# A change to a kernel

A Trainium2 kernel in Tile for eight cores. Each change is traced through the code before it is run; then its result is given, and at the end why.

## The inputs

From the reference program:

~~~python
D_MODEL = 1024
BATCH = 1
SEQ = 256
DEPTH = 1
HEAD_DIM = D_MODEL // 16
N_FOX_HEADS = 8
N_MOBA_HEADS = 8
FOX_WIDTH = N_FOX_HEADS * HEAD_DIM
MOBA_WIDTH = N_MOBA_HEADS * HEAD_DIM
IN_COLS = 3 * FOX_WIDTH + N_FOX_HEADS + 3 * MOBA_WIDTH + 2 * D_MODEL
Q_BLOCK = 128
MOBA_BLOCK = 256
MOBA_TOPK = 3
MOBA_Q_CHUNK = 32
PEER_HEADS = 8
PEER_N_KEYS = 128
PEER_N_EXPERTS = PEER_N_KEYS * PEER_N_KEYS
PEER_TOPK = 16
PEER_QUERY_DIM = 256
PEER_HALF = PEER_QUERY_DIM // 2
PEER_TOKEN_CHUNK = 128
EPS = 1e-6
NEG = -1e30
kernel_name = "hybrid_fox_moba_peer_adaln_block"
_drawn_inputs = setup_float32
def setup_float32(seed: int = 0) -> dict:
    key = jax.random.key(0)
    ks = jax.random.split(key, 20)
    D = D_MODEL
    nrm = lambda k, shape, s: jax.random.normal(k, shape, jnp.float32) * s
    return {
        "x": nrm(ks[0], (BATCH, SEQ, D), 1.0),
        "c": nrm(ks[1], (BATCH, D), 1.0),
        "w_ada": nrm(ks[2], (DEPTH, D, 6 * D), D ** -0.5),
        "b_ada": nrm(ks[3], (DEPTH, 6 * D), 0.02),
        "norm1_g": 1.0 + nrm(ks[4], (DEPTH, D), 0.05),
        "w_in": nrm(ks[5], (DEPTH, D, IN_COLS), D ** -0.5),
        "b_fgate": jnp.linspace(1.0, 4.0, N_FOX_HEADS, dtype=jnp.float32)[None, :] + nrm(ks[6], (DEPTH, N_FOX_HEADS), 0.1),
        "fox_q_g": 1.0 + nrm(ks[7], (DEPTH, HEAD_DIM), 0.05),
        "fox_k_g": 1.0 + nrm(ks[8], (DEPTH, HEAD_DIM), 0.05),
        "moba_q_g": 1.0 + nrm(ks[9], (DEPTH, HEAD_DIM), 0.05),
        "moba_k_g": 1.0 + nrm(ks[10], (DEPTH, HEAD_DIM), 0.05),
        "w_up_fox": nrm(ks[11], (DEPTH, FOX_WIDTH, D), FOX_WIDTH ** -0.5),
        "w_up_moba": nrm(ks[12], (DEPTH, MOBA_WIDTH, D), MOBA_WIDTH ** -0.5),
        "w_out": nrm(ks[13], (DEPTH, D, D), D ** -0.5),
        "norm2_g": 1.0 + nrm(ks[14], (DEPTH, D), 0.05),
        "w_peer_q": nrm(ks[15], (DEPTH, D, PEER_HEADS * PEER_QUERY_DIM), D ** -0.5),
        "peer_sub_keys": nrm(ks[16], (DEPTH, PEER_HEADS, 2, PEER_N_KEYS, PEER_HALF), PEER_HALF ** -0.5),
        "peer_u": nrm(ks[17], (DEPTH, PEER_N_EXPERTS, D), D ** -0.5),
        "peer_v": nrm(ks[18], (DEPTH, PEER_N_EXPERTS, D), (PEER_HEADS * PEER_TOPK) ** -0.5),
    }
def setup_float32(seed=0):
    import zlib
    import numpy as np
    out = dict(_drawn_inputs(seed))
    spreads = {}
    factors = {'b_ada': 3.555,
     'norm1_g': 3.81,
     'fox_q_g': 8.0,
     'fox_k_g': 8.0,
     'moba_q_g': 8.0,
     'moba_k_g': 8.0,
     'norm2_g': 7.963}
    for name, (base, spread) in spreads.items():
        noise = np.random.default_rng([zlib.crc32(name.encode()), seed]).standard_normal(out[name].shape)
        drawn = base * np.exp(spread * noise) if base else spread * noise
        out[name] = jnp.asarray(drawn.astype(out[name].dtype))
    for name, factor in factors.items():
        out[name] = (out[name] * factor).astype(out[name].dtype)
    return out
def setup_inputs():
    return {k: jnp.asarray(v).astype(jnp.bfloat16) for k, v in setup_float32(0).items()}
~~~

## The kernel

This version passes the check below.

~~~python
import concourse.bass as bass
from concourse import mybir
F32 = mybir.dt.float32
BF = mybir.dt.bfloat16
U32 = mybir.dt.uint32
AL = mybir.AluOpType
ACT = mybir.ActivationFunctionType
AX = mybir.AxisListType
GROUPS = [list(range(8))]
ALL = ("core_a", "core_b", "hbm")
def input_shard_spec():
    return {
        "c": (None, ALL),
        "w_ada": (None, ALL, None),
        "w_up_fox": (None, None, ALL),
        "w_up_moba": (None, None, ALL),
        "w_out": (None, ALL, None),
        "b_fgate": (None, ALL),
        "w_peer_q": (None, None, ALL),
        "peer_sub_keys": (None, ALL, None, None, None),
        "peer_u": (None, ALL, None),
        "peer_v": (None, ALL, None),
    }
def kernel(tc, ins, outs):
    nc = tc.nc
    P = nc.gpsimd
    def dep(later, earlier, sync=True):
        cls = mybir.DependencyClass.Sync if sync else mybir.DependencyClass.NoSync
        tc.add_manual_dep(later.ins, earlier.ins.name, mybir.DependencyInfo(cls, mybir.DependencyReason.DATA),
                          reason="order")
    class InOrder:
        def __init__(self, engine):
            self.engine, self.last = engine, None
        def __getattr__(self, name):
            f = getattr(self.engine, name)
            if name in ("partition_id", "dma_start"):
                return f
            def call(*a, **k):
                i = f(*a, **k)
                if self.last is not None:
                    dep(i, self.last, sync=False)
                self.last = i
                return i
            return call
    V, S, T = InOrder(nc.vector), InOrder(nc.scalar), InOrder(nc.tensor)
    mm = T.matmul
    def exchange(dst, src, pat, kind):
        with tc.collective(replica_groups=GROUPS, shared_outs=[dst], sems=1) as cc:
            (r,) = cc.sems
            inc = cc.remote_dma_broadcast_einops(dst, src, remote_sem=r, **{kind: pat})
            cc.wait_inc(r, inc, acquire=[dst])
    def gather(dst, src):
        exchange(dst, src, "R p f -> S p R f", "repeat")
    def alltoall(dst, src):
        exchange(dst, src, "R p S f -> S p R f", "rearrange")
    with tc.sbuf_pool(name="sb", bufs=1) as sb, tc.psum_pool(name="ps", bufs=6) as psp, \
            tc.psum_pool(name="pr", bufs=2) as psr:
        shared = {"wa2": "s2", "wt": "s2", "wa1": "s3", "gs0": "s3", "xr": "s4", "gs1": "s4",
                  "junk": "s5", "h2": "s5", "hh": "s6", "oa0": "s6", "hl": "s7", "oa1": "s7", "wg": "s8", "ob0": "s8",
                  "wi": "s9", "ob1": "s9", "ya": "s10", "y0_s": "s10", "xo_s": "s11", "y0_r": "s11"}
        def tile(name, shape, dt=F32):
            return sb.tile(shape, dt, name=name, tag=shared.get(name, name))
        def bank(name, dt=F32, pool=psp):
            n = 512 if dt == F32 else 1024
            return pool.tile([128, n], dt, name=name, tag="bank")
        last_act = [S.preload_act_table_set("natural_log_exp_and_others")]
        def act(*a, **k):
            i = S.activation(*a, **k)
            dep(i, last_act[0], sync=False)
            return i
        def switch(name, prev):
            i = S.preload_act_table_set(name)
            dep(i, prev, sync=False)
            last_act[0] = i
            return i
        win = ins["w_in"][0]
        last_load = []
        def load(out, in_, after=None):
            i = nc.sync.dma_start(out=out, in_=in_)
            if last_load:
                dep(i, last_load[-1], sync=False)
            last_load.append(i)
            if after is not None:
                dep(i, after)
            return i
        cc_ = tile("cc", [128, 1], BF)
        S.dma_start(out=cc_[:], in_=ins["c"][0].rearrange("(p o) -> p o", o=1))
        vec = tile("vec", [64, 128], BF)
        S.dma_start(out=vec[0:8, :], in_=ins["norm1_g"][0].rearrange("(k p) -> k p", p=128))
        S.dma_start(out=vec[8:16, :], in_=ins["norm2_g"][0].rearrange("(k p) -> k p", p=128))
        S.dma_start(out=vec[16:64, :], in_=ins["b_ada"][0].rearrange("(k p) -> k p", p=128))
        brow = tile("brow", [128, 1], BF)
        V.memset(brow[:], 0.0)
        xr = tile("xr", [128, 2, 1024], BF)
        load(xr[:, 0], ins["x"][0, 0:128])
        wa1 = tile("wa1", [128, 2048], BF)
        load(wa1[:], ins["w_ada"][0, :, 0:2048])
        load(xr[:, 1], ins["x"][0, 128:256])
        pid = nc.sync.partition_id()
        pidv = V.partition_id()
        wi = tile("wi", [128, 8, 385], BF)
        def load_wi(j, o, after=None):
            return load(wi[:, :, j * 64:(j + 1) * 64],
                        win[:, bass.ds(pid * 64 + o, 64)].rearrange("(k p) c -> p k c", p=128), after)
        for j, o in enumerate((0, 1544)):
            load_wi(j, o)
        ones_w = tile("ones_w", [128, 256], BF)
        V.memset(ones_w[:], 1.0)
        def warm(n):
            pw_ = bank("warm", pool=psr)
            for i in range(n):
                mm(pw_[:, 0:256], ones_w[:, 0:128], ones_w[:], start=True, stop=True)
        warm(18)
        ones_b = tile("ones_b", [128, 128], BF)
        ident = tile("ident", [128, 128], BF)
        V.memset(ones_b[:], 1.0)
        P.affine_select(out=ident[:], in_=ones_b[:], pattern=[[1, 128]], base=0, channel_multiplier=-1,
                        compare_op=AL.is_equal, fill=0.0)
        gvec = tile("gvec", [2, 128], BF)
        slopes = tile("slopes", [128, 8])
        for r in range(8):
            P.memset(slopes[:, r:r + 1], 8.0 * 2.0 ** -(r + 1))
        alib = tile("alib", [128, 256], BF)
        kpos = tile("kpos", [1, 256])
        P.iota(kpos[:], pattern=[[1, 256]], base=0, channel_multiplier=0, allow_small_or_imprecise_dtypes=True)
        P.memset(alib[:], 0.0)
        eps = tile("eps", [128, 1])
        V.memset(eps[:], 1e-6)
        bones = tile("bones", [128, 128])
        V.memset(bones[:], 0.0)
        V.memset(bones[0:64, 0:64], 1.0)
        V.memset(bones[64:128, 64:128], 1.0)
        V.tensor_scalar(alib[0:1, :], kpos[:], slopes[0:1, bass.ds(pidv, 1)], None, AL.mult)
        ones_f = tile("ones_f", [128, 128])
        P.memset(ones_f[:], 1.0)
        identf = tile("identf", [128, 128])
        P.affine_select(out=identf[:], in_=ones_f[:], pattern=[[1, 128]], base=0, channel_multiplier=-1,
                        compare_op=AL.is_equal, fill=0.0)
        tri = tile("tri", [128, 256])
        P.memset(tri[:, 128:256], 1.0)
        P.affine_select(out=tri[:, 0:128], in_=ones_f[:], pattern=[[1, 128]], base=0, channel_multiplier=-1,
                        compare_op=AL.is_ge, fill=0.0)
        negm = tile("negm", [128, 128], BF)
        zer = tile("zer", [128, 128])
        P.memset(zer[:], 0.0)
        P.affine_select(out=negm[:], in_=zer[:], pattern=[[-1, 128]], base=0, channel_multiplier=1,
                        compare_op=AL.is_ge, fill=-1e30)
        iota = tile("iota", [128, 128, 16], BF)
        iok = tile("iok", [128, 16, 16], BF)
        P.iota(iota[:], pattern=[[1, 128], [0, 16]], base=0, channel_multiplier=0, allow_small_or_imprecise_dtypes=True)
        P.iota(iok[:], pattern=[[0, 16], [1, 16]], base=0, channel_multiplier=0, allow_small_or_imprecise_dtypes=True)
        ec = tile("ec", [128, 1])
        act(ec[:], cc_[:], ACT.Exp, scale=-1.0)
        V.tensor_scalar_add(ec[:], ec[:], 1.0)
        V.reciprocal(ec[:], ec[:])
        V.tensor_tensor(ec[:], ec[:], cc_[:], AL.mult)
        sc = tile("sc", [128, 2], BF)
        V.tensor_copy(sc[:, 0:1], ec[:])
        V.tensor_tensor(sc[:, 1:2], ec[:], sc[:, 0:1], AL.subtract)
        def modulation(name, w, n):
            pm = bank(f"pm{name}")
            for j in range(n):
                i_ = mm(pm[:, 2 * j:2 * j + 2], w[:, j * 128:(j + 1) * 128], sc[:], start=(j == 0), stop=(j == n - 1))
            mp = tile(f"mp{name}", [128, n])
            i_ = V.tensor_reduce(mp[:], pm[:, 0:2 * n].rearrange("p (j two) -> p j two", two=2), AX.X, AL.add)
            mg = tile(f"mg{name}", [128, 8, n])
            gather(mg[:], mp[:])
            return mg, i_
        def total(name, mg, n):
            m = tile(f"m{name}", [128, n])
            V.tensor_reduce(m[:], mg[:].rearrange("p r j -> p j r"), AX.X, AL.add)
            return m
        junk = tile("junk", [128, 1024], BF)
        rst = tile("rst", [128, 2])
        xn = []
        dgh = [tile(f"dgh{b}", [128, 128], BF) for b in range(2)]
        dgl = [tile(f"dgl{b}", [128, 128], BF) for b in range(2)]
        def rms(b):
            o = slice(b, b + 1)
            act(junk[:], xr[:, b], ACT.Square, accum_out=rst[:, o])
            act(rst[:, o], rst[:, o], ACT.Ln, scale=1.0 / 1024, bias=eps[:])
            act(rst[:, o], rst[:, o], ACT.Exp, scale=-0.5)
        def diagonal(b):
            o = slice(b, b + 1)
            V.tensor_scalar(dgh[b][:], ident[:], rst[:, o], None, AL.mult)
            V.scalar_tensor_tensor(dgl[b][:], ident[:], rst[:, o], dgh[b][:], AL.mult, AL.subtract)
        def scaled(b):
            for g in range(2):
                px = bank(f"px{b}{g}")
                for i in range(4):
                    k = 4 * g + i
                    for n_, dg in ((0, dgh[b]), (1, dgl[b])):
                        mm(px[:, i * 128:(i + 1) * 128], xr[:, b, k * 128:(k + 1) * 128], dg[:], start=(n_ == 0), stop=(n_ == 1))
                    xn.append(px[:, i * 128:(i + 1) * 128])
        rms(0)
        diagonal(0)
        ms1, mod_mm = modulation("1", wa1, 16)
        scaled(0)
        rms(1)
        pvt = bank("pvt", BF)
        T.transpose(pvt[:, 0:64], vec[0:64, :], ident[0:64, 0:64])
        vt = tile("vt", [128, 64])
        V.tensor_copy(vt[:], pvt[:, 0:64])
        bvt = vt[:, 16:64]
        warm(10)
        gg = tile("gg", [128, 1])
        def gains():
            pgt = bank("pgt", BF, pool=psr)
            T.transpose(pgt[:, 0:2], gvec[:], ident[0:2, 0:2])
            V.tensor_copy(gt[:], pgt[:, 0:2])
            V.tensor_tensor(gg[:], gt[:, 0:1], gt[:, 1:2], AL.mult)
        gt = tile("gt", [128, 2])
        load_wi(2, 512, after=mod_mm)
        for j, o in ((3, 2056), (4, 1024), (5, 2568)):
            load_wi(j, o)
        load(wi[:, :, 384:385], win[:, bass.ds(pid + 1536, 1)].rearrange("(k p) c -> p k c", p=128))
        for row, lo, nm in ((0, 0, "fox_q_g"), (0, 64, "moba_q_g"), (1, 0, "fox_k_g"), (1, 64, "moba_k_g")):
            load(out=gvec[row:row + 1, lo:lo + 64], in_=ins[nm][:, :])
        load(out=brow[0:1, :], in_=ins["b_fgate"][:, :])
        m1 = total("1", ms1, 16)
        a1 = tile("a1", [128, 8])
        sh1 = tile("sh1", [128, 8])
        bhl = tile("bhl", [128, 8, 2], BF)
        V.tensor_tensor(a1[:], m1[:, 8:16], bvt[:, 8:16], AL.add)
        V.tensor_tensor(sh1[:], m1[:, 0:8], bvt[:, 0:8], AL.add)
        V.scalar_tensor_tensor(a1[:], a1[:], 1.0, vt[:, 0:8], AL.add, AL.mult)
        V.tensor_copy(bhl[:, :, 0], sh1[:])
        V.tensor_scalar(dgh[1][:], ident[:], rst[:, 1:2], None, AL.mult)
        V.tensor_tensor(bhl[:, :, 1], sh1[:], bhl[:, :, 0], AL.subtract)
        V.scalar_tensor_tensor(dgl[1][:], ident[:], rst[:, 1:2], dgh[1][:], AL.mult, AL.subtract)
        scaled(1)
        hh = tile("hh", [128, 2, 8, 128], BF)
        hl = tile("hl", [128, 2, 8, 128], BF)
        def split(b, ks=(0, 4, 1, 5, 2, 6, 3, 7)):
            for k in ks:
                act(hh[:, b, k, :], xn[8 * b + k], ACT.Copy, scale=a1[:, k:k + 1])
                V.scalar_tensor_tensor(hl[:, b, k, :], xn[8 * b + k], a1[:, k:k + 1], hh[:, b, k, :], AL.mult, AL.subtract)
        split(0)
        uT = tile("uT", [128, 8, 2048], BF)
        wg = tile("wg", [128, 8, 2, 128], BF)
        for j in range(2):
            load(wg[:, :, j, :], win[:, bass.ds(pid * 128 + 3080 + j * 1024, 128)].rearrange("(k p) c -> p k c", p=128))
        wup = tile("wup", [128, 8, 128], BF)
        load(wup[0:64], ins["w_up_fox"][0].rearrange("(h p) c -> p h c", p=64))
        load(wup[64:128], ins["w_up_moba"][0].rearrange("(h p) c -> p h c", p=64))
        wo = tile("wo", [128, 1024], BF)
        load(wo[:], ins["w_out"][0])
        xw = tile("xw", [32, 1024], BF)
        for b in range(2):
            load(xw[b * 16:(b + 1) * 16, :], ins["x"][0, bass.ds(pid * 16 + b * 128, 16)])
        wa2 = tile("wa2", [128, 4096], BF)
        kr = tile("kr", [128, 2, 128], BF)
        wq = tile("wq", [128, 8, 256], BF)
        vv = tile("vv", [128, 16, 1024], BF)
        def load_v(i, after=None, src="peer_v"):
            return load(vv[:, 2 * i:2 * i + 2, :],
                        ins[src][0, i * 256:(i + 1) * 256, :].rearrange("(a p) d -> p a d", p=128), after)
        load(wa2[:], ins["w_ada"][0, :, 2048:6144])
        load_v(0, None, "peer_u")
        bcol = tile("bcol", [128, 3])
        fbias = tile("fbias", [128, 1])
        def qk_bias():
            pbias = bank("pbias", pool=psr)
            for j in range(2):
                for k in range(8):
                    mm(pbias[:, 2 * j:2 * j + 2], wi[:, k, j * 128:(j + 1) * 128], bhl[:, k, :],
                       start=(j == 0 and k == 0), stop=(j == 1 and k == 7))
            V.tensor_reduce(bcol[:, 0:2], pbias[:, 0:4].rearrange("p (j two) -> p j two", two=2), AX.X, AL.add)
        def value_bias():
            pvb = bank("pvb", pool=psr)
            for k in range(8):
                mm(pvb[:, 0:2], wi[:, k, 256:384], bhl[:, k, :], start=(k == 0), stop=False)
            for c in range(2):
                for k in range(8):
                    mm(pvb[:, 16:17], bhl[:, k, c:c + 1].to_broadcast([128, 128]), wi[:, k, 384:385], start=False, stop=False)
            mm(pvb[:, 16:17], ones_b[:], brow[:], start=False, stop=True)
            V.tensor_reduce(bcol[:, 2:3], pvb[:, 0:2], AX.X, AL.add)
            V.tensor_copy(fbias[:], pvb[:, 16:17])
        qkn = tile("qkn", [128, 2, 256])
        qkb = tile("qkb", [128, 2, 256])
        sqk = tile("sqk", [128, 2, 256])
        rqk = tile("rqk", [128, 2, 256])
        vs = tile("vs", [128, 2, 128], BF)
        fz = tile("fz", [128, 2])
        fa = tile("fa", [128, 2])
        lf = tile("lf", [128, 2])
        pz, pv = {}, {}
        def project_qk(b, between=()):
            between = dict(between)
            pz[b] = bank(f"pz{b}")
            for n, k in enumerate((0, 4, 1, 5, 2, 6, 3, 7)):
                for h_ in (hh, hl):
                    for j in range(2):
                        mm(pz[b][:, j * 128:(j + 1) * 128], wi[:, k, j * 128:(j + 1) * 128], h_[:, b, k, :],
                           start=(n == 0 and h_ is hh and j == 0), stop=(n == 7 and h_ is hl and j == 1))
                if n in between:
                    between[n]()
        def project_f(b):
            pv[b] = bank(f"pv{b}")
            for h_ in (hh, hl):
                for k in range(8):
                    mm(pv[b][:, 128:129], h_[:, b, k, :], wi[:, k, 384:385], start=(h_ is hh and k == 0), stop=(h_ is hl and k == 7))
        def project_v(b):
            for k in range(8):
                mm(pv[b][:, 0:128], hh[:, b, k, :], wi[:, k, 256:384], start=(k == 0), stop=(k == 7))
        def squares(b):
            for j in range(2):
                act(sqk[:, b, j * 128:(j + 1) * 128], pz[b][:, j * 128:(j + 1) * 128], ACT.Square, bias=bcol[:, j:j + 1])
            V.tensor_scalar(qkb[:, b, 0:128], pz[b][:, 0:128], bcol[:, 0:1], gg[:, 0:1], AL.add, AL.mult)
            V.tensor_scalar(qkb[:, b, 128:256], pz[b][:, 128:256], bcol[:, 1:2], None, AL.add)
        def normalise(b):
            pn = bank(f"pn{b}", pool=psr)
            mm(pn[:, 0:256], bones[:], sqk[:, b], start=True, stop=True)
            return pn
        def rsqrt(b, pn):
            act(rqk[:, b], pn[:, 0:256], ACT.Ln, scale=1.0 / 64, bias=eps[:])
            act(rqk[:, b], rqk[:, b], ACT.Exp, scale=-0.5)
        def scale_qk(b):
            V.tensor_tensor(qkn[:, b], qkb[:, b], rqk[:, b], AL.mult)
        def forget(b):
            o = slice(b, b + 1)
            V.tensor_tensor(fz[:, o], pv[b][:, 128:129], fbias[:], AL.add)
            V.scalar_tensor_tensor(fa[:, o], fz[:, o], -1.0, fz[:, o], AL.mult, AL.min)
            act(fa[:, o], fa[:, o], ACT.Exp)
            act(fa[:, o], fa[:, o], ACT.Ln, bias=1.0)
            V.tensor_scalar(fz[:, o], fz[:, o], 0.0, None, AL.min)
            V.tensor_tensor(lf[:, o], fa[:, o], fz[:, o], AL.subtract)
            V.tensor_scalar(lf[:, o], lf[:, o], 8.0, None, AL.mult)
        pb = tile("pb", [128, 2, 384], BF)
        pe = tile("pe", [128, 2, 384])
        pt = tile("pt", [128, 2, 384], BF)
        y_own = tile("y_own", [128, 2, 128], BF)
        ya = tile("ya", [128, 2, 8, 128], BF)
        rz = tile("rz", [128, 2, 2])
        pss = {}
        def scores(q):
            n = (128, 256)[q]
            pss[q] = [bank(f"s{q}{h}", pool=psp if q else psr)[:, 0:n] for h in range(2)]
            mm(pss[q][1], ones_b[:], alib[:, 0:n], start=True, stop=False)
            mm(pss[q][0], lf[:, 0:1].to_broadcast([128, 128]), tri[:, 0:n], start=True, stop=False)
            if q:
                mm(pss[q][0][:, 128:256], lf[:, 1:2].to_broadcast([128, 128]), tri[:, 0:128], start=False, stop=False)
            for h in range(2):
                mm(pss[q][h][:, n - 128:n], ident[:], negm[:], start=False, stop=False)
            for h in range(2):
                r_ = slice(64 * h, 64 * h + 64)
                for kb in range(q + 1):
                    mm(pss[q][h][:, kb * 128:(kb + 1) * 128], qkn[r_, q, 0:128], qkn[r_, kb, 128:256],
                       start=False, stop=(kb == q))
        def softmax(q):
            c0, n = ((0, 128), (128, 256))[q]
            mx = tile(f"mx{q}", [128, 2])
            nm = tile(f"nm{q}", [128, 2])
            zs = tile(f"zs{q}", [128, 2])
            for h in range(2):
                V.tensor_reduce(mx[:, h:h + 1], pss[q][h], AX.X, AL.max)
                V.tensor_scalar(nm[:, h:h + 1], mx[:, h:h + 1], -0.125, None, AL.mult)
                i_ = act(pe[:, h, c0:c0 + n], pss[q][h], ACT.Exp, scale=0.125, bias=nm[:, h:h + 1],
                         accum_out=zs[:, h:h + 1])
            for h in range(2):
                V.reciprocal(rz[:, q, h:h + 1], zs[:, h:h + 1])
                V.tensor_scalar(pb[:, h, c0:c0 + n], pe[:, h, c0:c0 + n], rz[:, q, h:h + 1], None, AL.mult)
            return i_
        def turn(q):
            c0, n = ((0, 128), (128, 256))[q]
            ptp = bank(f"ptp{q}", BF)
            ptv = ptp[:, 0:2 * n].rearrange("p (h c) -> p h c", h=2)
            for h in range(2):
                for c in range(0, n, 128):
                    T.transpose(ptv[:, h, c:c + 128], pb[:, h, c0 + c:c0 + c + 128], ident[:])
            V.tensor_copy(pt[:, :, c0:c0 + n], ptv)
        def values(q):
            c0 = (0, 128)[q]
            py = bank(f"py{q}")
            for h in range(2):
                r_ = slice(64 * h, 64 * h + 64)
                for kb in range(q + 1):
                    mm(py[r_, 0:128], vs[:, kb, r_], pt[:, h, c0 + kb * 128:c0 + (kb + 1) * 128],
                       start=(kb == 0), stop=(kb == q))
            i_ = V.tensor_scalar(y_own[:, q], py[:, 0:128], bcol[:, 2:3], None, AL.add)
            gather(ya[:, q], y_own[:, q])
            return i_
        put = {}
        def turn_u(e):
            put[e] = bank(f"ut{e}", BF)
            for k in range(8):
                T.transpose(put[e][:, k * 128:(k + 1) * 128], vv[:, e, k * 128:(k + 1) * 128], ident[:])
        def keep_u(e, copy):
            return copy(uT[:, :, e * 128:(e + 1) * 128], put[e][:].rearrange("p (k c) -> p k c", k=8))
        def transpose_u(e, copy=None):
            turn_u(e)
            return keep_u(e, copy or S.copy)
        sg = tile("sg", [128, 2, 256])
        gb = tile("gb", [128, 2])
        def gate_bias():
            pgb = bank("pgb")
            for j in range(2):
                for k in range(8):
                    mm(pgb[:, 2 * j:2 * j + 2], wg[:, k, j, :], bhl[:, k, :], start=(j == 0 and k == 0), stop=(j == 1 and k == 7))
            V.tensor_reduce(gb[:], pgb[:, 0:4].rearrange("p (j two) -> p j two", two=2), AX.X, AL.add)
        def gates(b):
            pg = bank(f"pg{b}")
            for j in range(2):
                for k in range(8):
                    mm(pg[:, j * 128:(j + 1) * 128], wg[:, k, j, :], hh[:, b, k, :], start=(j == 0 and k == 0),
                       stop=(j == 1 and k == 7))
            return pg
        def sigmoids(b, pg):
            for j in range(2):
                V.tensor_scalar(sg[:, b, j * 128:(j + 1) * 128], pg[:, j * 128:(j + 1) * 128], gb[:, j:j + 1], -40.0,
                                AL.add, AL.max)
            act(sg[:, b], sg[:, b], ACT.Exp, scale=-1.0)
            act(sg[:, b], sg[:, b], ACT.Ln, bias=1.0)
            return act(sg[:, b], sg[:, b], ACT.Exp, scale=-1.0)
        mxa = tile("mxa", [128, 2, 256])
        mix = tile("mix", [128, 2, 128], BF)
        xo_s = tile("xo_s", [128, 2, 8, 8, 16], BF)
        xo_r = tile("xo_r", [128, 2, 8, 128], BF)
        x2 = tile("x2", [128, 2, 8, 16])
        sq2 = tile("sq2", [128, 2, 8, 16], BF)
        rs2 = tile("rs2", [128, 2, 16])
        ms2_ = tile("ms2_", [128, 16])
        nw = tile("nw", [128, 16])
        xa2 = tile("xa2", [128, 2, 8, 16])
        h2o = tile("h2o", [128, 2, 8, 16], BF)
        h2 = tile("h2", [128, 2, 8, 128], BF)
        h2v = h2[:].rearrange("p b r (k t) -> p b k r t", k=8)
        def bc(ap):
            return ap.unsqueeze(2).to_broadcast([128, 8, 16])
        def sum_over_cores(name, rec):
            pr_ = bank(name)
            for r in range(8):
                i_ = mm(pr_[:, 0:128], ident[:], rec[:, r, :], start=(r == 0), stop=(r == 7))
            return pr_[:, 0:128], i_
        mix_done = []
        pus = {}
        def mixer_up(b):
            pus[b] = [bank(f"pu{b}{j}") for j in range(2)]
            for j in range(2):
                for h in range(8):
                    i_ = mm(pus[b][j][:, 0:128], wup[64 * j:64 * j + 64, h, :], ya[64 * j:64 * j + 64, b, h, :],
                            start=(h == 0), stop=(h == 7))
            return i_
        def mixer_gate(b):
            for j in range(2):
                V.tensor_tensor(mxa[:, b, j * 128:(j + 1) * 128], sg[:, b, j * 128:(j + 1) * 128], pus[b][j][:, 0:128], AL.mult)
            mix_done.append(V.tensor_tensor(mix[:, b], mxa[:, b, 0:128], mxa[:, b, 128:256], AL.add))
        def mixer_out(b):
            for g in range(2):
                po = bank(f"xo{b}{g}")
                for i in range(4):
                    d = 4 * g + i
                    mm(po[:, i * 128:(i + 1) * 128], wo[:, d * 128:(d + 1) * 128], mix[:, b], start=True, stop=True)
                i_ = (V.tensor_copy if g else S.copy)(xo_s[:, b, :, 4 * g:4 * g + 4, :].rearrange("p s i t -> p i s t"),
                                                      po[:].rearrange("p (i s t) -> p i s t", i=4, s=8))
            alltoall(xo_r[:, b], xo_s[:, b].rearrange("p s i t -> p s (i t)"))
            return i_
        def residual(b):
            red, first = sum_over_cores(f"xor{b}", xo_r[:, b])
            V.tensor_tensor(x2[:, b], red.rearrange("p (k t) -> p k t", k=8), bc(gate1), AL.mult)
            V.tensor_tensor(x2[:, b], x2[:, b], xo[:, b], AL.add)
            act(sq2[:, b], x2[:, b], ACT.Square)
            V.tensor_tensor(xa2[:, b], x2[:, b], bc(a2[:]), AL.mult)
            return first
        def second_norm(b, between=()):
            between = list(between)
            ps2 = bank(f"ssq2{b}")
            for k in range(8):
                mm(ps2[:, 0:16], ones_b[:], sq2[:, b, k, :], start=(k == 0), stop=(k == 7))
            r_ = rs2[:, b]
            if b == 0:
                act(r_, ps2[:, 0:16], ACT.Ln, scale=1.0 / 1024, bias=eps[:])
                act(r_, r_, ACT.Exp, scale=-0.5)
            else:
                steps = [lambda: V.tensor_scalar(ms2_[:], ps2[:, 0:16], 1.0 / 1024, 1e-6, AL.mult, AL.add),
                         lambda: V.tensor_scalar(nw[:].bitcast(U32), ms2_[:].bitcast(U32), 1, None, AL.logical_shift_right),
                         lambda: V.tensor_scalar(r_.bitcast(U32), nw[:].bitcast(U32), -1.0, float(0x5F3759DF), AL.mult, AL.add)]
                steps += [lambda: V.tensor_tensor(nw[:], r_, r_, AL.mult),
                          lambda: V.scalar_tensor_tensor(nw[:], nw[:], -0.5, ms2_[:], AL.mult, AL.mult),
                          lambda: V.scalar_tensor_tensor(r_, nw[:], 1.5, r_, AL.add, AL.mult)] * 2
                for step in steps:
                    step()
                    if between:
                        between.pop(0)()
            V.tensor_tensor(xa2[:, b], xa2[:, b], r_.unsqueeze(1).to_broadcast([128, 8, 16]), AL.mult)
            if between:
                between.pop(0)()
            done = V.tensor_tensor(h2o[:, b], xa2[:, b], bc(shift2), AL.add)
            gather(h2[:, b], h2o[:, b].rearrange("p k t -> p (k t)"))
            for step in between:
                step()
            return done
        xo = tile("xo", [128, 2, 8, 16])
        kT = tile("kT", [128, 256], BF)
        def own_tokens():
            pw = bank("pw", BF)
            for k in range(8):
                T.transpose(pw[:, k * 32:(k + 1) * 32], xw[:, k * 128:(k + 1) * 128], ident[0:32, 0:32])
            V.tensor_copy(xo[:].rearrange("p b k t -> p k b t"), pw[:, 0:256].rearrange("p (k b t) -> p k b t", k=8, b=2))
        def keys():
            pk_ = bank("pkt", BF)
            for a in range(2):
                T.transpose(pk_[:, a * 128:(a + 1) * 128], kr[:, a, :], ident[:])
            S.copy(kT[:], pk_[:, 0:256])
        qT = tile("qT", [128, 2, 256], BF)
        st = tile("st", [128, 2, 2, 16])
        it = tile("it", [128, 2, 2, 16], U32)
        itb = tile("itb", [128, 2, 2, 16], BF)
        tv = tile("tv", [128, 2, 16])
        tp = tile("tp", [128, 2, 16], U32)
        pkk = tile("pkk", [128, 2, 3, 16])
        cand = tile("cand", [128, 2, 16, 16])
        gz = tile("gz", [128, 2])
        nv = tile("nv", [128, 2])
        gx = tile("gx", [128, 2, 16])
        gd = tile("gd", [128, 2, 16])
        pab = tile("pab", [128, 2, 2, 16], U32)
        pabf = tile("pabf", [128, 2, 2, 16], BF)
        oh = tile("oh", [128, 2, 2, 16, 16], BF)
        pkT = tile("pkT", [16, 2, 3, 128], BF)
        pr = tile("pr", [128, 2, 3, 16], BF)
        q_done = {}
        pq = {}
        def query(b):
            pq[b] = bank(f"pqq{b}")
            for half in range(2):
                for k in range(8):
                    mm(pq[b][:, half * 128:(half + 1) * 128], wq[:, k, half * 128:(half + 1) * 128], h2v[:, b, k],
                       start=(k == 0), stop=(k == 7))
        def query_keep(b, copy):
            return copy(qT[:, :, b * 128:(b + 1) * 128], pq[b][:, 0:256].rearrange("p (h t) -> p h t", h=2))
        def query_scores(b):
            psc = bank(f"psc{b}", pool=psr)
            for half in range(2):
                mm(psc[:, half * 128:(half + 1) * 128], qT[:, half, b * 128:(b + 1) * 128],
                   kT[:, half * 128:(half + 1) * 128], start=True, stop=True)
            return psc
        def route(b, psc):
            route_top(b, psc)
            route_rest(b)
        wcs = {}
        def top_steps(b, psc):
            o = [psc[:, half * 128:(half + 1) * 128] for half in range(2)]
            w = [tile(f"w{b}{half}", [128, 128]) for half in range(2)]
            return [
                lambda: V.max(st[:, b, 0, 0:8], o[0]),
                lambda: V.max(st[:, b, 1, 0:8], o[1]),
                lambda: V.match_replace(w[0][:], st[:, b, 0, 0:8], o[0], -3e38),
                lambda: V.match_replace(w[1][:], st[:, b, 1, 0:8], o[1], -3e38),
                lambda: V.max(st[:, b, 0, 8:16], w[0][:]),
                lambda: V.max(st[:, b, 1, 8:16], w[1][:]),
                lambda: V.max_index(it[:, b, 0, 0:8], st[:, b, 0, 0:8], o[0]),
                lambda: V.tensor_tensor(cand[:, b], st[:, b, 0, :].unsqueeze(2).to_broadcast([128, 16, 16]),
                                        st[:, b, 1, :].unsqueeze(1).to_broadcast([128, 16, 16]), AL.add),
                lambda: V.max_index(it[:, b, 0, 8:16], st[:, b, 0, 8:16], w[0][:]),
                lambda: V.max_index(it[:, b, 1, 0:8], st[:, b, 1, 0:8], o[1]),
                lambda: V.max_index(it[:, b, 1, 8:16], st[:, b, 1, 8:16], w[1][:]),
            ]
        def route_top(b, psc):
            for step in top_steps(b, psc):
                step()
        def rest_steps(b):
            cv_ = cand[:, b].rearrange("p a c -> p (a c)")
            wc = tile(f"wc{b}", [128, 256])
            return [
                lambda: V.max(tv[:, b, 0:8], cv_),
                lambda: V.tensor_copy(itb[:, b], it[:, b]),
                lambda: V.match_replace(wc[:], tv[:, b, 0:8], cv_, -3e38),
                lambda: V.tensor_scalar(nv[:, b:b + 1], tv[:, b, 0:1], -0.5, None, AL.mult),
                lambda: V.max(tv[:, b, 8:16], wc[:]),
                lambda: act(gx[:, b], tv[:, b], ACT.Tanh, scale=0.5, bias=nv[:, b:b + 1]),
                lambda: V.max_index(tp[:, b, 0:8], tv[:, b, 0:8], cv_),
                lambda: V.max_index(tp[:, b, 8:16], tv[:, b, 8:16], wc[:]),
                lambda: V.tensor_scalar(gd[:, b], gx[:, b], -1.0, 1.0, AL.mult, AL.add),
                lambda: V.tensor_scalar(pab[:, b, 0], tp[:, b], 4, None, AL.logical_shift_right),
                lambda: V.tensor_scalar(pab[:, b, 1], tp[:, b], 15, None, AL.bitwise_and),
                lambda: V.reciprocal(gd[:, b], gd[:, b]),
                lambda: V.tensor_copy(pabf[:, b], pab[:, b]),
                lambda: V.scalar_tensor_tensor(gx[:, b], gx[:, b], 1.0, gd[:, b], AL.add, AL.mult),
                lambda: V.tensor_tensor(oh[:, b].rearrange("p h k a -> p (h k) a"),
                                        pabf[:, b].rearrange("p h k -> p (h k)").unsqueeze(2).to_broadcast([128, 32, 16]),
                                        iok[:, 0:1, :].to_broadcast([128, 32, 16]), AL.is_equal),
                lambda: V.tensor_reduce(gz[:, b:b + 1], gx[:, b], AX.X, AL.add),
                lambda: V.tensor_tensor(oh[:, b], oh[:, b], itb[:, b].unsqueeze(2).to_broadcast([128, 2, 16, 16]), AL.mult),
                lambda: V.reciprocal(gz[:, b:b + 1], gz[:, b:b + 1]),
                lambda: V.tensor_reduce(pkk[:, b, 0:2, :], oh[:, b], AX.X, AL.add),
                lambda: V.tensor_scalar(pkk[:, b, 2, :], gx[:, b], gz[:, b:b + 1], None, AL.mult),
            ]
        def route_rest(b):
            for step in rest_steps(b):
                step()
        sent = {}
        def send_routes(b):
            ppk = bank(f"ppk{b}", pool=psr)
            for v_ in range(3):
                T.transpose(ppk[0:16, v_ * 128:(v_ + 1) * 128], pkk[:, b, v_, :], identf[:])
            sent[b] = S.copy(pkT[:, b].rearrange("p v t -> p (v t)"), ppk[0:16, 0:384])
            exchange(pr[:, b], pkT[:, b], "R k v (S t) -> S (R k) v t", "rearrange")
        gr = tile("gr", [128, 2, 8, 16, 16], BF)
        hots, dens = {}, {}
        def one_hots(b):
            oa = tile(f"oa{b}", [128, 128, 16], BF)
            ob = tile(f"ob{b}", [128, 128, 16], BF)
            for dst, v_ in ((ob, 1), (oa, 0)):
                V.tensor_tensor(dst[:], pr[:, b, v_, :].unsqueeze(1).to_broadcast([128, 128, 16]), iota[:], AL.is_equal)
            V.tensor_tensor(ob[:], ob[:], pr[:, b, 2, :].unsqueeze(1).to_broadcast([128, 128, 16]), AL.mult)
            hots[b] = oa, ob
        def densify(b):
            oa, ob = hots[b]
            gs = tile(f"gs{b}", [128, 128, 16], BF)
            for g in range(4):
                pgm = bank(f"pgm{b}{g}")
                pgv = pgm[:].rearrange("p (i t) -> p i t", t=4)
                for t in range(4):
                    mm(pgv[:, :, t], ob[:, :, 4 * g + t], oa[:, :, 4 * g + t], start=True, stop=True)
                dens[b] = S.copy(gs[:, :, 4 * g:4 * g + 4], pgv)
            alltoall(gr[:, b].rearrange("p r i t -> p r (i t)"), gs[:].rearrange("p (s i) t -> p s (i t)", s=8))
        ga = tile("ga", [128, 2, 16, 128], BF)
        wt = tile("wt", [128, 2, 16, 128], BF)
        pas = {}
        def half_a(b, g, half):
            if half == 0:
                pas[b, g] = bank(f"pa{b}{g}")
            pa = pas[b, g]
            for i in (2 * half, 2 * half + 1):
                e = 4 * g + i
                for k in range(8):
                    i_ = mm(pa[:, i * 128:(i + 1) * 128], uT[:, k, e * 128:(e + 1) * 128], h2v[:, b, k],
                            start=(k == 0), stop=(k == 7))
            return i_
        def gelu(b, g):
            return act(ga[:, b, 4 * g:4 * g + 4].rearrange("p e t -> p (e t)"), pas[b, g][:], ACT.Gelu_apprx_tanh)
        def experts_a(b, g):
            half_a(b, g, 0)
            half_a(b, g, 1)
            return gelu(b, g)
        def weigh(b):
            for e in range(0, 16, 4):
                V.tensor_tensor(wt[:, b, e:e + 4, :].rearrange("p e (r t) -> p e r t", r=8),
                                ga[:, b, e:e + 4].rearrange("p e (r t) -> p e r t", r=8),
                                gr[:, b, :, e:e + 4, :].rearrange("p r e t -> p e r t"), AL.mult)
        orow, pys = {}, {}
        def experts_y(b, ks, half=None, between=None):
            n = len(ks)
            if half != 1:
                pys[b, ks[0]] = bank(f"yo{b}{ks[0]}")
            py_ = pys[b, ks[0]]
            for e in {None: range(16), 0: range(8), 1: range(8, 16)}[half]:
                for i, d in enumerate(ks):
                    mm(py_[:, i * 128:(i + 1) * 128], vv[:, e, d * 128:(d + 1) * 128], wt[:, b, e, :],
                       start=(e == 0 and i == 0), stop=(e == 15 and i == n - 1))
        def keep_y(b, ks, dst, at):
            n = len(ks)
            v = pys[b, ks[0]][:, 0:n * 128].rearrange("p (i s t) -> p i s t", i=n, s=8)
            for j in range(2):
                i0, i1 = j * n // 2, (j + 1) * n // 2
                (V.tensor_copy if j else S.copy)(
                    dst[:, :, at + i0:at + i1, :].rearrange("p s i t -> p i s t"), v[:, i0:i1])
        def buffers(name, n):
            return tile(f"{name}_s", [128, 8, n, 16], BF), tile(f"{name}_r", [128, 8, n * 16], BF)
        def send_y(bufs):
            alltoall(bufs[1][:], bufs[0][:].rearrange("p s i t -> p s (i t)"))
        def sum_y(b, k0, n, rec):
            red = bank(f"yor{b}{k0}")
            for r in range(8):
                mm(red[:, 0:n * 16], ident[:], rec[:, r, :], start=(r == 0), stop=(r == 7))
            u_ = tile(f"u{b}{k0}", [128, n, 16])
            o = tile(f"o{b}{k0}", [128, n, 16], BF)
            V.tensor_tensor(u_[:], red[:, 0:n * 16].rearrange("p (k t) -> p k t", k=n),
                            gate2[:, k0:k0 + n].unsqueeze(2).to_broadcast([128, n, 16]), AL.mult)
            V.tensor_tensor(o[:], u_[:], x2[:, b, k0:k0 + n, :], AL.add)
            pt_ = bank(f"pot{b}{k0}", BF)
            for i in range(n):
                T.transpose(pt_[0:16, i * 128:(i + 1) * 128], o[:, i, :], ident[:])
            if b not in orow:
                orow[b] = tile(f"orow{b}", [16, 1024], BF)
            V.tensor_copy(orow[b][:, k0 * 128:(k0 + n) * 128], pt_[0:16, 0:n * 128])
        def emit(b, k0, n):
            oall = tile(f"oall{b}{k0}", [128, n * 128], BF)
            c = slice(k0 * 128, (k0 + n) * 128)
            exchange(oall[:], orow[b][:, c], "R t d -> S (R t) d", "repeat")
            nc.sync.dma_start(out=outs[0][0, b * 128:(b + 1) * 128, c], in_=oall[:])
        def values_copy(b):
            (V.tensor_copy if b else S.copy)(vs[:, b], pv[b][:, 0:128])
        def middle():
            gains()
            value_bias()
        project_qk(0, {0: lambda: warm(2), 1: qk_bias, 2: lambda: warm(1), 3: lambda: warm(1), 5: middle})
        split(1, (0, 4))
        project_f(0)
        squares(0)
        warm(5)
        pn0 = normalise(0)
        forget(0)
        split(1, (1,))
        rsqrt(0, pn0)
        project_v(0)
        gate_bias()
        warm(4)
        scale_qk(0)
        scores(0)
        split(1, (5,))
        pg0 = gates(0)
        warm(3)
        softmax(0)
        values_copy(0)
        turn(0)
        warm(5)
        ya0 = values(0)
        sigmoids(0, pg0)
        ms2, mp2 = modulation("2", wa2, 32)
        warm(3)
        turn_u(0)
        load_v(1, mixer_up(0), "peer_u")
        turn_u(1)
        warm(4)
        mixer_gate(0)
        split(1, (2, 6))
        keep_u(0, S.copy)
        xo_done = mixer_out(0)
        load_v(2, xo_done, "peer_u")
        load_v(3, xo_done, "peer_u")
        m2 = total("2", ms2, 32)
        V.tensor_tensor(m2[:], m2[:], bvt[:, 16:48], AL.add)
        gate1, shift2, scale2, gate2 = (m2[:, 8 * i:8 * i + 8] for i in range(4))
        a2 = tile("a2", [128, 8])
        V.scalar_tensor_tensor(a2[:], scale2, 1.0, vt[:, 8:16], AL.add, AL.mult)
        own_tokens()
        split(1, (3, 7))
        keep_u(1, S.copy)
        project_qk(1, {5: lambda: turn_u(2)})
        keep_u(2, S.copy)
        residual(0)
        project_f(1)
        h2a = second_norm(0)
        load(wq[:], ins["w_peer_q"][0].rearrange("(k p) c -> p k c", p=128), h2a)
        load(kr[:], ins["peer_sub_keys"][0, 0].rearrange("a n c -> n a c"))
        for i in (4, 5):
            load_v(i, h2a, "peer_u")
        turn_u(3)
        squares(1)
        keep_u(3, S.copy)
        pn1 = normalise(1)
        forget(1)
        rsqrt(1, pn1)
        turn_u(4)
        project_v(1)
        keep_u(4, V.tensor_copy)
        pg1 = gates(1)
        scale_qk(1)
        turn_u(5)
        keep_u(5, S.copy)
        scores(1)
        values_copy(1)
        sigmoids(1, pg1)
        keys()
        query(0)
        last_exp = softmax(1)
        load_v(6, last_exp, "peer_u")
        query_keep(0, S.copy)
        switch("gelu_apprx_tanh_and_others", last_exp)
        half_a(0, 0, 0)
        turn(1)
        turn_u(6)
        psc0 = query_scores(0)
        top = top_steps(0, psc0)
        for _ in range(4):
            top.pop(0)()
        half_a(0, 0, 1)
        ya1 = values(1)
        load_v(7, ya1, "peer_u")
        keep_u(6, S.copy)
        gelu(0, 0)
        turn_u(7)
        keep_u(7, V.tensor_copy)
        turn_u(8)
        keep_u(8, S.copy)
        for step in top:
            step()
        turn_u(9)
        half_a(0, 1, 0)
        mixer_up(1)
        keep_u(9, S.copy)
        mixer_gate(1)
        turn_u(10)
        half_a(0, 1, 1)
        keep_u(10, S.copy)
        gelu(0, 1)
        xo1 = mixer_out(1)
        load_v(0, xo1)
        load_v(1, xo1)
        turn_u(11)
        keep_u(11, V.tensor_copy)
        turn_u(12)
        keep_u(12, S.copy)
        half_a(0, 2, 0)
        turn_u(13)
        keep_u(13, S.copy)
        rest = rest_steps(0)
        for _ in range(8):
            rest.pop(0)()
        xor1 = residual(1)
        load_v(2, xor1)
        load_v(3)
        for step in rest:
            step()
        half_a(0, 2, 1)
        gelu(0, 2)
        turn_u(14)
        keep_u(14, S.copy)
        turn_u(15)
        keep_u(15, S.copy)
        h2b = second_norm(1)
        half_a(0, 3, 0)
        send_routes(0)
        q3 = half_a(0, 3, 1)
        load_v(4, q3)
        load_v(5)
        gelu(0, 3)
        one_hots(0)
        query(1)
        query_keep(1, S.copy)
        half_a(1, 0, 0)
        psc1 = query_scores(1)
        half_a(1, 0, 1)
        gelu(1, 0)
        half_a(1, 1, 0)
        half_a(1, 1, 1)
        gelu(1, 1)
        densify(0)
        load_v(6, dens[0])
        load_v(7)
        route_top(1, psc1)
        rest = rest_steps(1)
        for _ in range(9):
            rest.pop(0)()
        weigh(0)
        for step in rest:
            step()
        half_a(1, 2, 0)
        half_a(1, 2, 1)
        gelu(1, 2)
        half_a(1, 3, 0)
        half_a(1, 3, 1)
        gelu(1, 3)
        lo, hi = (0, 1, 2, 3), (4, 5, 6, 7)
        y0, y1, y2, y3 = buffers("y0", 8), buffers("y1", 4), buffers("y2", 2), buffers("y3", 2)
        experts_y(0, lo, 0)
        send_routes(1)
        experts_y(0, lo, 1)
        one_hots(1)
        keep_y(0, lo, y0[0], 0)
        experts_y(0, hi, 0)
        densify(1)
        experts_y(0, hi, 1)
        weigh(1)
        keep_y(0, hi, y0[0], 4)
        send_y(y0)
        experts_y(1, lo)
        keep_y(1, lo, y1[0], 0)
        send_y(y1)
        sum_y(0, 0, 8, y0[1])
        emit(0, 0, 8)
        experts_y(1, (4, 5))
        keep_y(1, (4, 5), y2[0], 0)
        send_y(y2)
        sum_y(1, 0, 4, y1[1])
        emit(1, 0, 4)
        experts_y(1, (6, 7))
        keep_y(1, (6, 7), y3[0], 0)
        send_y(y3)
        sum_y(1, 4, 2, y2[1])
        sum_y(1, 6, 2, y3[1])
        emit(1, 4, 4)
~~~

## The check

Each version is built for the chip and then run in the instruction-level simulator with its race detector on. The run must end, and the outputs must be finite and agree with the reference within bounds. A version can fail by a data race, a semaphore race, a deadlock, NaN or inf, wrong values, a read of memory that it has not written, or a refusal by the build. The simulator fills memory that was never written with NaN and refuses most reads of bytes that still belong to an earlier tile. Tile gives a tile its slot at its first write; tiles of one tag take their slots in the order in which the code first writes them, while other ready work may be reordered; a deadlock over slots is found when the kernel is built. The race detector takes semaphore waits and drains, with what follows from them, as order. Queue order serves between TensorE's matmuls and transposes, except in the row-tile case below; on another engine it does not order a compute instruction's write after an earlier compute instruction's read, whatever the distance. It also counts as data races, when nothing orders them, two engines on one PSUM bank and 32-partition quadrant, reads included; two matmuls from different row tiles of one tiling mode into one bank and quadrant; and two Pool instructions in which different Q7 cores both read or both write the same 16 partitions, the cores being counted from each operand's start partition. A wait on an engine's compute instruction covers its earlier compute instructions. Most reads of SBUF or PSUM bytes last written under another tensor's name are refused, padding included.

## Change 1, to the kernel above

~~~diff
--- before.py
+++ after.py
@@ -601,8 +601,8 @@
         def one_hots(b):
             oa = tile(f"oa{b}", [128, 128, 16], BF)
             ob = tile(f"ob{b}", [128, 128, 16], BF)
-            for dst, v_ in ((ob, 1), (oa, 0)):
-                V.tensor_tensor(dst[:], pr[:, b, v_, :].unsqueeze(1).to_broadcast([128, 128, 16]), iota[:], AL.is_equal)
+            P.tensor_tensor(oa[:], pr[:, b, 0, :].unsqueeze(1).to_broadcast([128, 128, 16]), iota[:], AL.is_equal)
+            V.tensor_tensor(ob[:], pr[:, b, 1, :].unsqueeze(1).to_broadcast([128, 128, 16]), iota[:], AL.is_equal)
             V.tensor_tensor(ob[:], ob[:], pr[:, b, 2, :].unsqueeze(1).to_broadcast([128, 128, 16]), AL.mult)
             hots[b] = oa, ob
         def densify(b):
@@ -613,7 +613,7 @@
                 pgv = pgm[:].rearrange("p (i t) -> p i t", t=4)
                 for t in range(4):
                     mm(pgv[:, :, t], ob[:, :, 4 * g + t], oa[:, :, 4 * g + t], start=True, stop=True)
-                dens[b] = S.copy(gs[:, :, 4 * g:4 * g + 4], pgv)
+                dens[b] = (V.tensor_copy if g == 1 else S.copy)(gs[:, :, 4 * g:4 * g + 4], pgv)
             alltoall(gr[:, b].rearrange("p r i t -> p r (i t)"), gs[:].rearrange("p (s i) t -> p s (i t)", s=8))
         ga = tile("ga", [128, 2, 16, 128], BF)
         wt = tile("wt", [128, 2, 16, 128], BF)
@@ -799,47 +799,45 @@
         rest = rest_steps(0)
         for _ in range(8):
             rest.pop(0)()
-        xor1 = residual(1)
-        load_v(2, xor1)
-        load_v(3)
-        for step in rest:
-            step()
+        load_v(2, residual(1))
         half_a(0, 2, 1)
         gelu(0, 2)
         turn_u(14)
+        h2b = second_norm(1, rest[:6])
+        load_v(3, h2b)
+        for step in rest[6:]:
+            step()
         keep_u(14, S.copy)
         turn_u(15)
         keep_u(15, S.copy)
-        h2b = second_norm(1)
         half_a(0, 3, 0)
+        half_a(0, 3, 1)
+        gelu(0, 3)
+        query(1)
         send_routes(0)
-        q3 = half_a(0, 3, 1)
-        load_v(4, q3)
+        load_v(4, sent[0])
         load_v(5)
-        gelu(0, 3)
-        one_hots(0)
-        query(1)
         query_keep(1, S.copy)
         half_a(1, 0, 0)
+        one_hots(0)
         psc1 = query_scores(1)
-        half_a(1, 0, 1)
+        load_v(6, half_a(1, 0, 1))
         gelu(1, 0)
         half_a(1, 1, 0)
+        route_top(1, psc1)
+        densify(0)
+        load_v(7, dens[0])
         half_a(1, 1, 1)
         gelu(1, 1)
-        densify(0)
-        load_v(6, dens[0])
-        load_v(7)
-        route_top(1, psc1)
         rest = rest_steps(1)
-        for _ in range(9):
+        for _ in range(8):
             rest.pop(0)()
+        half_a(1, 2, 0)
+        half_a(1, 2, 1)
+        gelu(1, 2)
         weigh(0)
         for step in rest:
             step()
-        half_a(1, 2, 0)
-        half_a(1, 2, 1)
-        gelu(1, 2)
         half_a(1, 3, 0)
         half_a(1, 3, 1)
         gelu(1, 3)
@@ -847,8 +845,8 @@
         y0, y1, y2, y3 = buffers("y0", 8), buffers("y1", 4), buffers("y2", 2), buffers("y3", 2)
         experts_y(0, lo, 0)
         send_routes(1)
+        one_hots(1)
         experts_y(0, lo, 1)
-        one_hots(1)
         keep_y(0, lo, y0[0], 0)
         experts_y(0, hi, 0)
         densify(1)
~~~

### Trace

1. Hunks in order.
 - `one_hots`: the `oa` comparison moves to `P.tensor_tensor`; `ob` stays on V. Tags are s6 (`hh`,`oa0`), s7 (`hl`,`oa1`), s8 (`wg`,`ob0`) and s9 (`wi`,`ob1`).
 - `densify`: the copy for `g == 1` goes to `V.tensor_copy`, into `gs` columns 4:8.
 - Main sequence: `second_norm(1, rest[:6])` moves ahead of `keep_u(14)`. `query(1)` moves ahead of `send_routes(0)`. `one_hots(0)`, `route_top(1)` and `densify(0)` move, `load_v(3..7)` get other triggers, eight rest steps are popped instead of nine, and `weigh(0)` follows `gelu(1, 2)`.
 - Tail: `one_hots(1)` moves before `experts_y(0, lo, 1)`.

2. Operands of the Pool instruction. `oa[:]` is [128,128,16] BF. `pr[:, b, 0, :].unsqueeze(1).to_broadcast([128, 128, 16])` and `iota[:]` have the same shape. All three are in SBUF and start at partition 0, so the Pool ban on PSUM is not touched. Each Q7 core k works on partitions 16k to 16k+15 of every operand, so no two cores share a group. The compared values are indices 0 to 127, exact in bf16. The Trainium skill lists `tensor_tensor` on GpSimd as an ordinary elementwise op, but does not list each comparison. No printed line makes is_equal illegal there.

3. Who writes those bytes first? `iota` is written once by `P.iota` under its own name, on the same cores. `pr[:, b]` is written by the exchange in `send_routes(b)`, whose `cc.wait_inc(r, inc, acquire=[dst])` precedes `one_hots(b)` in program order for b=0 and b=1. `P` is the bare `nc.gpsimd`, without the InOrder chain. Does that lose an order? InOrder adds only `sync=False` edges; data dependencies come from tile accesses, so the Pool instruction still waits for `pr`, and the matmul reading `oa` waits for Pool. Closed.

4. Slots of `oa` and `ob`. `oa0` takes s6 after `hh`, whose last readers are `gates(1)`, `project_v(1)` and the earlier `split(1, ...)` on V, all traced far before. `oa1` takes s7 after `hl`, last read by `project_f(1)`. `ob0` follows `wg` (`gates(1)`) and `ob1` follows `wi` (`project_v(1)`). Each tag still has the same two tenants in the same order, so no slot waits for something behind its own new writer.

5. Could the Pool queue block a remote send that another core needs? If sends are issued from Pool, `P.tensor_tensor` for b=0 waits for the routes of all cores. Those sends come before it on each core. The next exchange in the code is `densify(0)`'s alltoall, which needs `oa0` anyway. For b=1 the next is `densify(1)`'s alltoall. No earlier send stands behind the wait.

6. `densify`, by hand. g=0: S writes `gs[:, :, 0:4]`. g=1: V writes 4:8. g=2 and g=3: S writes 8:12 and 12:16. The four column sets are disjoint. Each `pgm` bank is a separate tile of the six, read by one engine after its matmuls; another engine's later use of the bank waits for its release. V reads fp32 PSUM and writes bf16 SBUF, which is legal. `dens[b]` ends as the S.copy of g=3; does that leave the alltoall unguarded against V? The alltoall reads all of `gs`, so it depends on V's write as well. `dens` itself serves only as the trigger for `load_v(7)`.

7. `second_norm(1, rest[:6])`. `rest_steps` has 20 entries; 8 popped leaves 12. `rest[:6]` is entries 8 to 13 and `rest[6:]` is entries 14 to 19, so each runs once. The b=1 branch has 3+6=9 steps and pops one entry after each of the first six; the `between` list is then empty. `between = list(between)` copies, so `rest` is not shortened. Entry 8 reads `gx` from the Tanh of entry 5, already traced. Entries 12, 9 and 10 precede 14. `nw` and `ms2_` belong to the norm alone, and `gx`, `gd`, `pab` to the route. Results are unchanged.

8. PSUM count. psp: `pa02` closes at `gelu(0, 2)`; then `ut14` and `ssq21` are live together (2). `ut15`, then `pa03`, then `pqq1` and `pa10` (2). During `densify(0)`, `pa11` is held open while the four `pgm` banks cycle, at most 5 live. psr with two slots: `ppk0` is read by S before `psc1` is read through `route_top`; `ppk1` comes later. The most is 2, with no wait on a later reader.

9. Could moving `densify(0)` inside the open `pa11` damage it? The zero region is a bank by quadrant, and `pgm` tiles are other banks. `half_a(1, 1, 1)` writes columns 256 to 511 with `start=(k == 0)`. The skill page on PSUM says that clears bits and not data, and columns 0 to 255 are complete. Safe.

10. Queue cycles. T: `query(1)` waits for the h2 gather, fed by `h2b` on V and preceding nothing it needs. `densify(0)` waits for Pool, V and the routes, all fed by earlier T work. V: `one_hots(0)` waits for routes(0), then `route_top(1)` for `psc1`. `query_scores(1)` needs `query_keep` on S, not `one_hots`. S: the g=2 copy needs only its matmuls. No edge points backwards.

11. Loads. Pairs 2 to 7 are each loaded once with peer_v. `load_v(3, h2b)` rewrites `vv` 6:8, read by `turn_u(6)` and `turn_u(7)` earlier. `load_v(6, half_a(1, 0, 1))` rewrites 12:14, after `turn_u(12)` and `turn_u(13)`. `load_v(7, dens[0])` rewrites 14:16, after `turn_u(15)`. Tile tracks these overwrites besides the manual triggers. `sent[0]` is set by the line above its use, and `half_a` returns its last matmul. No trigger depends on a later load.

12. The remaining moves. The eight pops of `rest_steps(1)` include the Tanh, traced before `gelu(1, 2)`. `weigh(0)` still follows `gelu(0, 3)` and gr(0), and precedes `experts_y(0, lo, 0)`. `send_routes(1)` follows all twenty steps. The order of exchanges stays xo(1), h2(1), routes(0), gr(0), routes(1), gr(1), y0, so each wait keeps its own increments.

13. Forecast: a pass. The riskiest access is Pool writing `oa` into a slot formerly `hh` or `hl` and TensorE reading it; the tile dependency through `hots[b] = oa, ob` into `mm(pgv[:, :, t], ob..., oa...)` closes it. The remaining doubt is the comparison op on Pool at build.

Verdict before the run: it passes the check (chance of passing: 84 in 100).

### Result

The version was refused by the build.

~~~text
AssertionError: tensor_tensor on nc.gpsimd: is_equal with in0 dt.bfloat16, in1 dt.bfloat16 and out dt.bfloat16 has no Pool-engine datapath: with a floating-point out the Pool engine runs only pow, or add, subtract and mult on floating-point inputs (neuron-cc: NCC_IBIR766 "the Pool engine only supports pow/add/subtract/mult for float TensorTensor", or NCC_IXCG966 / NCC_IXCG083 when in0 is a 32- or 64-bit integer); use nc.vector.tensor_tensor
~~~

## Trying a fix

The message rejects `is_equal` on `nc.gpsimd` with `in0`, `in1` and `out` all bfloat16: with a floating-point output, Pool runs only pow, add, subtract and mult. Change 1 brought this about by moving the `oa` comparison to `P.tensor_tensor`; `pr`, `iota` and `oa` are all `BF`. Step 2 left the operation's legality open, and it is already refused at the first call, `one_hots(0)`. The same line serves `one_hots(1)`; the other calls on `P` are memsets, iotas and selects. A repair that keeps work on Pool needs a supported Pool operation there, with `oa` still ending as 0 or 1. Subtracting `iota` from the index gives an integer from -127 to 127, exact in bf16, and zero exactly where they match. Vector then compares that difference with 0.0 in place. This keeps the two-tensor operation on Pool, while a plain return to `V` would drop the move.

~~~diff
--- before.py
+++ after.py
@@ -602,7 +602,8 @@
             oa = tile(f"oa{b}", [128, 128, 16], BF)
             ob = tile(f"ob{b}", [128, 128, 16], BF)
-            P.tensor_tensor(oa[:], pr[:, b, 0, :].unsqueeze(1).to_broadcast([128, 128, 16]), iota[:], AL.is_equal)
+            P.tensor_tensor(oa[:], pr[:, b, 0, :].unsqueeze(1).to_broadcast([128, 128, 16]), iota[:], AL.subtract)
             V.tensor_tensor(ob[:], pr[:, b, 1, :].unsqueeze(1).to_broadcast([128, 128, 16]), iota[:], AL.is_equal)
             V.tensor_tensor(ob[:], ob[:], pr[:, b, 2, :].unsqueeze(1).to_broadcast([128, 128, 16]), AL.mult)
+            V.tensor_scalar(oa[:], oa[:], 0.0, None, AL.is_equal)
             hots[b] = oa, ob
         def densify(b):
~~~

Subtract on bf16 is in the message's own list, and the Vector comparison turns the exact difference into the same one-hot. Tile makes Vector wait for Pool and TensorE wait for Vector. The new wait on the Vector queue depends only on routes that were sent earlier, so it closes no cycle. No tile is added. The remaining risk is a second fault in the reordered schedule that the refusal hid. Chance of passing: 86 in 100.

The patched version passed the check.

The run confirms that Pool's subtract builds and that the whole patched version passes; it was not run on a chip. The patch cures the fault for the check. It gives up moving the comparison off Vector: Pool keeps only the subtraction, and Vector again runs three instructions per call of `one_hots`, as before change 1, the last of which waits for Pool. The forecast's "depends only on routes that were sent earlier" is false: Pool's write of `oa` also waits for the last uses of `hh` or `hl` in its slot.

## Why change 1 failed

The rule that decides the case is the one the message states: Pool runs only a short list of arithmetic operations when a `tensor_tensor` has a floating-point output, and a comparison is not among them. Before the change, the loop over `((ob, 1), (oa, 0))` ran both comparisons on V, so no Pool instruction carried one with such operands.

On a chip. The build refuses this version, so no program exists and nothing reaches a chip.

The trace in hindsight. Step 2 went wrong. It checked memory, start partitions, shapes and exactness of the indices, then closed with "No printed line makes is_equal illegal there." That sentence shows only that no ban was found, not that the operation is allowed. It treated an elementwise op listed for GpSimd in one form as cover for another. Step 13 named the comparison on Pool as the remaining doubt, but forecast a pass at 84.

The printed code gave a hint: the kernel's existing calls on `P` are `memset`, `iota` and `affine_select`, where `compare_op=AL.is_equal` is an argument of a different instruction, and both comparisons of `one_hots` stood on V. That marked the call as a new pairing of engine and operation.

Step 1 is also loose on the loads: it gives `load_v(3..7)` other triggers, but `load_v(5)` has no trigger of its own before or after the change. This has no part in the refusal. The patched version keeps the reordering, and its pass bears out the forecast for the rest of the change as far as the check goes.

To carry over. When a change moves a `tensor_tensor` to `nc.gpsimd`, check the ALU operation together with its dtypes: by the message, a floating-point output there allows only pow, or add, subtract and mult on floating-point inputs, so a comparison is refused.
